# A change to a kernel

A Trainium2 kernel in raw Bass. Each change is traced through the code before it is run; then its result is given, and at the end why.

## The inputs

From the reference program:

~~~python
D_MODEL = 1024
BATCH = 1
SEQ = 512
DEPTH = 2
HEAD_DIM = 64
A_HEADS = 6
A_PATTERNS = ((128, 1), (512, 4), (2048, 16))
B_HEADS = 6
C_Q_HEADS = 6
C_KV_HEADS = 2
C_GROUP = C_Q_HEADS // C_KV_HEADS
C_WINDOW = 128
N_BRANCHES = 3
A_WIDTH = A_HEADS * HEAD_DIM
B_WIDTH = B_HEADS * HEAD_DIM
C_Q_WIDTH = C_Q_HEADS * HEAD_DIM
C_KV_WIDTH = C_KV_HEADS * HEAD_DIM
IN_SIZES = (A_WIDTH, A_WIDTH, A_WIDTH, B_WIDTH, B_WIDTH, B_WIDTH, B_HEADS,
            C_Q_WIDTH, C_KV_WIDTH, C_KV_WIDTH, N_BRANCHES * D_MODEL)
IN_COLS = sum(IN_SIZES)
BLOCK = 128
ROPE_THETA = 10000.0
RMS_EPS = 1e-6
NEG_INF = -1e30
PEER_HEADS = 8
PEER_DK = 256
PEER_DK_HALF = PEER_DK // 2
N_KEYS = 128
N_EXPERTS = N_KEYS * N_KEYS
PEER_TOPK = 16
PEER_CHUNK = 128
kernel_name = "hybrid_dilated_fox_swasink_peer"
_drawn_inputs = setup_inputs
def setup_inputs(seed: int = 0) -> dict:
    key = jax.random.key(seed)
    ks = jax.random.split(key, 18)
    f32 = jnp.float32
    def nrm(k, shape, scale):
        return jax.random.normal(k, shape, f32) * scale
    return {
        "x": nrm(ks[0], (BATCH, SEQ, D_MODEL), 1.0),
        "positions": jnp.broadcast_to(jnp.arange(SEQ, dtype=jnp.int32), (BATCH, SEQ)),
        "norm1_g": 1.0 + nrm(ks[1], (DEPTH, D_MODEL), 0.05),
        "w_in": nrm(ks[2], (DEPTH, D_MODEL, IN_COLS), D_MODEL ** -0.5),
        "b_forget": 2.0 + nrm(ks[3], (DEPTH, B_HEADS), 0.5),
        "sinks": nrm(ks[4], (DEPTH, C_Q_HEADS), 0.5),
        "b_gate": nrm(ks[5], (DEPTH, N_BRANCHES, D_MODEL), 0.1),
        "w_br_a": nrm(ks[6], (DEPTH, A_WIDTH, D_MODEL), A_WIDTH ** -0.5),
        "w_br_b": nrm(ks[7], (DEPTH, B_WIDTH, D_MODEL), B_WIDTH ** -0.5),
        "w_br_c": nrm(ks[8], (DEPTH, C_Q_WIDTH, D_MODEL), C_Q_WIDTH ** -0.5),
        "w_out": nrm(ks[9], (DEPTH, D_MODEL, D_MODEL), D_MODEL ** -0.5),
        "norm2_g": 1.0 + nrm(ks[10], (DEPTH, D_MODEL), 0.05),
        "peer_wq": nrm(ks[11], (DEPTH, D_MODEL, PEER_HEADS * PEER_DK), D_MODEL ** -0.5),
        "peer_k1": nrm(ks[12], (DEPTH, N_KEYS, PEER_DK_HALF), PEER_DK_HALF ** -0.5),
        "peer_k2": nrm(ks[13], (DEPTH, N_KEYS, PEER_DK_HALF), PEER_DK_HALF ** -0.5),
        "peer_u": nrm(ks[14], (DEPTH, N_EXPERTS, D_MODEL), D_MODEL ** -0.5),
        "peer_v": nrm(ks[15], (DEPTH, N_EXPERTS, D_MODEL), PEER_HEADS ** -0.5),
        "final_g": 1.0 + nrm(ks[16], (D_MODEL,), 0.05),
    }
def setup_inputs(seed=0):
    import zlib
    import numpy as np
    out = dict(_drawn_inputs(seed))
    spreads = {}
    factors = {'sinks': 5.131}
    for name, (base, spread) in spreads.items():
        noise = np.random.default_rng([zlib.crc32(name.encode()), seed]).standard_normal(out[name].shape)
        drawn = base * np.exp(spread * noise) if base else spread * noise
        out[name] = __import__('jax').numpy.asarray(drawn.astype(out[name].dtype))
    for name, factor in factors.items():
        out[name] = (out[name] * factor).astype(out[name].dtype)
    return out
~~~

## The kernel

This version passes the check below. Parts that the changes do not touch are left out, as marked.

~~~python
from contextlib import ExitStack
import numpy as np
import concourse.bass as bass
from concourse import mybir
ALU = mybir.AluOpType
ACT = mybir.ActivationFunctionType
F32 = mybir.dt.float32
F32R = mybir.dt.float32r
I32 = mybir.dt.int32
U32 = mybir.dt.uint32
AX = mybir.AxisListType
P = 128
T, D = 512, 1024
NT, NK = T // P, D // P
DH = 64
HEADS = 6
HP = HEADS // 2
TOPK = 16
PH = 8
# ... lines 20 to 22 left out
CW = 2048
KV_CHUNKS, KV_COLS = 2, 4 * DH
PROJ_CHUNKS, PROJ_COLS = 4, 226
# ... lines 26 to 28 left out
C_ATT, C_MRG, C_OUT, C_WQ, C_U, C_V = KV_CHUNKS + HP * PROJ_CHUNKS, NK * 3, 4, PH, 64, 64
P_MRG = C_ATT // 2
P_OUT = P_MRG + C_MRG // 2
P_WQ = P_OUT + C_OUT // 2
P_U = P_WQ + C_WQ // 2
P_V = P_U + C_U // 2
PAIRS = P_V + C_V // 2
# ... lines 36 to 41 left out
NG = NU // NT
LB = (4, 5, 2, 3)
LS = len(LB)
# ... lines 45 to 58 stand in the diff
PI_PARTS = (6.28125, 0.00193500518798828125, TWO_PI - 6.28125 - 0.00193500518798828125)
PI_BELOW = float(np.nextafter(np.float32(np.pi), np.float32(0)))
def wait_alone(eng, sem, value, passed):
    eng.wait_ge(sem, value)
    eng.sem_inc(passed, 1)
class Count:
    def __init__(self, sem):
        self.sem, self.n = sem, 0
    def __call__(self, ins):
        ins.then_inc(self.sem, 1)
        self.n += 1
        return self.n
class Chain:
    def __init__(self, eng, sem, before, per, passed=None):
        self.eng, self.sem, self.before, self.per, self.n = eng, sem, before, per, 0
        self.passed = passed
    def __call__(self, ins):
        self.n += 1
        ins.then_inc(self.sem, 1)
        if self.passed:
            wait_alone(self.eng, self.sem, self.before + self.n, self.passed)
        else:
            self.eng.wait_ge(self.sem, self.before + self.n)
    def end(self):
        assert self.n == self.per, (self.n, self.per)
def bc(ap, axis, n):
    ap = ap.unsqueeze(axis)
    shape = list(ap.shape)
    shape[axis] = n
    return ap.broadcast_to(shape)
def blocks(br, qi):
# ... lines 90 to 97 stand in the diff
        def sem(name):
            return ctx.enter_context(nc.semaphore(name))
        ps = [ctx.enter_context(nc.psum_tensor(f"bank{i}", [P, T], F32)) for i in range(8)]
        h = sb("h", [P, NT, D])
        xT_hi, xT_lo = sb("xT_hi", [P, NK, T], F32R), sb("xT_lo", [P, NK, T], F32R)
        raw = [sb(f"raw{s}", [P, CW]) for s in range(2)]
        hi = [sb(f"hi{s}", [P, CW], F32R) for s in range(2)]
        lo = [sb(f"lo{s}", [P, CW], F32R) for s in range(2)]
        ident, iota = sb("ident_sb", [P, P]), sb("iota_sb", [P, P])
# ... lines 107 to 137 left out
        acc, part = sb("acc", [P, T], to=merge), sb("part", [P, T], to=merge)
        xs = sb("xs", [P, NT, D], to=merge)
        merge.close()
        mixer.close()
# ... lines 142 to 160 stand in the diff
        far_of = far_of.rearrange("p (x n) -> p x n", x=4)
        idx_t = sb("idx_t", [P, NT, 2, P], to=find)
# ... lines 163 to 177 stand in the diff
        zeros_ready, rows_zeroed = sem("zeros_ready"), sem("rows_zeroed")
        h_done, square_link, rstd_link, xs_done, x_ps, x_hi, x_lo = (
            sem(n) for n in ("h_done", "square_link", "rstd_link", "xs_done", "x_ps", "x_hi", "x_lo"))
        kv_ev, kv_link, kv_copied = sem("kv_ev"), sem("kv_link"), sem("kv_copied")
        proj_ev, rope_link, heads_ps, heads_act, heads_dve = (
            sem(n) for n in ("proj_ev", "rope_link", "heads_ps", "heads_act", "heads_dve"))
        f_ps, f_x, f_act, f_link, cum_hi, cum_lo = (
            sem(n) for n in ("f_ps", "f_x", "f_act", "f_link", "cum_hi", "cum_lo"))
        s_ps, mx_link, lg_done, ex_done, den_link, pn_done, tr_done, pt_done, pv_done, o_hi, o_lo = (
            sem(n) for n in ("s_ps", "mx_link", "lg_done", "ex_done", "den_link", "pn_done", "tr_done",
                             "pt_done", "pv_done", "o_hi", "o_lo"))
        sig_done, gated, acc_link, mg_hi_done, mg_lo_done, out_ps, out_added = (
            sem(n) for n in ("sig_done", "gated", "acc_link", "mg_hi_done", "mg_lo_done", "out_ps", "out_added"))
# ... lines 191 to 199 stand in the diff
        prod_done, w_hi_done, w_done, y_ps = (
            sem(n) for n in ("prod_done", "w_hi_done", "w_done", "y_ps"))
        final_in, out_ready, stored = sem("final_in"), sem("out_ready"), sem("stored")
        CR = 2
# ... lines 204 to 210 left out
        @block.sync
        def _(sp):
            for dst, src in first_loads:
# ... lines 214 to 223 stand in the diff
                sp.wait_ge(out_ready, tt + 1)
                sp.dma_start(out[tt], xs[:, tt]).then_inc(stored, 16)
            sp.wait_ge(stored, 16 * NT)
        @block.gpsimd
        def _(pool):
# ... lines 229 to 237 stand in the diff
                for br in range(3):
                    link(pool.memset(qT[br][0][DH:P, :], 0.0))
                    link(pool.memset(qT[br][1][0:DH, :], 0.0))
                link(pool.memset(cum[:].bitcast(F32), 0.0))
                link.end()
                wait_alone(pool, kv_link, 6 * (l + 1), pool_passed)
                with pool.Fori(0, HP) as hp:
                    b = l * HP + hp
                    wait_alone(pool, o_lo, NG * b + 1, pool_passed)
                    for x, col in enumerate((0, V_COL[2])):
                        pool.tensor_copy(proj[:, :, col:col + P],
                                         kv[:].rearrange("p t m c d -> p t (m c d)")[:, :, bass.ds(hp * DH + 2 * x * P, P)]
                                         ).then_inc(kv_copied, 1)
# ... lines 251 to 304 stand in the diff
                act.wait_ge(raw_in[s], 16 * p + 16)
                act.wait_ge(w_used, 2 * p + s + 1)
                act.activation(hi[s][:], raw[s][:], ACT.Copy).then_inc(hi_done, 1)
            def ahead(p, s):
                split_hi(p + s, 1 - s)
            def tile(tt):
                return slice(tt * P, tt * P + P)
            act.sem_inc(q_ev, CR)
            act.sem_inc(sc_ev, CR)
# ... lines 314 to 320 stand in the diff
            act.activation(sin[:], sin[:], ACT.Sin)
            act.activation(cos[:], cos[:], ACT.Sin).then_inc(tables_ready, 1)
            def squares(q):
                act.activation(rms[:, 0:1], eps[:], ACT.Sqrt)
                link = Chain(act, square_link, 2 * NT * q, 2 * NT)
                for tt in range(NT):
                    act.wait_ge(h_done, NT * q + tt + 1)
                    link(act.activation(xs[:, tt], h[:, tt], ACT.Square, accum_out=ss[:, tt:tt + 1]))
                    link(act.activation(rms[:, tt:tt + 1], ss[:, tt:tt + 1], ACT.Sqrt, scale=1.0 / D, bias=eps[:, 0:1]))
                link.end()
            def x_split_hi(q):
# ... lines 332 to 338 stand in the diff
                x_split_hi(2 * l)
                act.wait_ge(consts_in, CONSTS)
                for s in range(KV_CHUNKS):
                    ahead(lp, s)
                act.wait_ge(w_used, 2 * lp + KV_CHUNKS + CR)
# ... lines 344 to 348 left out
                with act.Fori(0, HP) as hp:
# ... lines 350 to 375 left out
                    for u in range(NU + O_HI - NT + 1):
# ... lines 377 to 393 left out
                        if u >= O_HI and (u - O_HI) % NT == 0:
                            g = (u - O_HI) // NT
                            br, hh, _ = UNITS[4 * g]
                            rows = slice(hh * DH, hh * DH + DH)
# ... lines 398 to 416 left out
                def q_evac(n, s):
                    act.wait_ge(w_used, 2 * (lp + P_WQ) + n + 1 + CR)
                    act.wait_ge(sc_ps, l * PH + n + 1)
# ... lines 420 to 422 left out
                def s_evac(n, s):
                    act.wait_ge(sc_ps, l * PH + n + 1 + CR)
                    for half in range(2):
                        last = act.activation(scores[:, n, half], ps[4 + 2 * s + half][:].rearrange("p (a n) -> p a n", a=NT), ACT.Copy)
# ... lines 427 to 432 stand in the diff
                            split_hi(lp + P_WQ + j + 1, s)
                            q_evac(2 * j + s + 1, 1 - s)
                        s_evac(2 * j + s, s)
                with act.Fori(0, PH // 2 - 1) as j:
                    q_steps(j, False)
                q_steps(PH // 2 - 1, True)
                def gelu(j, s, which):
# ... lines 440 to 450 stand in the diff
                        act.wait_ge(shift_ready, l + 1)
                        act.activation(g_t[:], g_t[:], ACT.Exp).then_inc(exp_ready, 1)
                    gelu(st // 2, st % 2, 0)
# ... lines 454 to 482 stand in the diff
                    act.activation(w_hi[:, s], act_in[:, s], ACT.Copy).then_inc(w_hi_done, 1)
                with act.Fori(J_TAIL, C_U // 2) as j:
                    for s in range(2):
# ... lines 486 to 499 stand in the diff
        def _(dve):
            def split_lo(p, s):
                dve.wait_ge(hi_done, 2 * p + s + 1)
                dve.tensor_tensor(lo[s][:], raw[s][:], hi[s][:].bitcast(F32), ALU.subtract).then_inc(lo_done, 1)
            def ahead(p, s):
                split_lo(p + s, 1 - s)
            dve.sem_inc(lo_done, CR)
            dve.sem_inc(o_lo, 1)
            dve.sem_inc(gated, CR)
            dve.sem_inc(out_added, CR)
            dve.sem_inc(w_done, CR)
# ... lines 511 to 544 left out
            def o_split_lo(b, hp, g):
                br, hh, _ = UNITS[4 * g]
                rows = slice(hh * DH, hh * DH + DH)
# ... lines 548 to 552 left out
            found, looked = Count(topk_link), Count(look_link)
            for l in range(DEPTH):
                lp = l * PAIRS
# ... lines 556 to 643 left out
                with dve.Fori(0, NK // M_BLOCKS) as j:
                    for m in range(3 * M_BLOCKS):
# ... lines 646 to 649 left out
                        dst = acc if br == 0 else part
# ... lines 651 to 659 left out
                for n in range(C_OUT):
                    s = n % 2
                    ahead(lp + P_OUT + n // 2, s)
                    for tp in range(2):
                        dve.wait_ge(out_ps, 2 * (l * C_OUT + n) + tp + 1)
                        hv = h[:, 2 * tp:2 * tp + 2, n * 256:(n + 1) * 256]
                        last = dve.tensor_tensor(hv, hv, ps[4 + 2 * s + tp][:].rearrange("p (a c) -> p a c", a=2), ALU.add)
                        if n == C_OUT - 1:
                            last.then_inc(h_done, 2)
                    if n < C_OUT - 1:
                        last.then_inc(out_added, 1)
# ... lines 671 to 676 stand in the diff
                        at[r] = found(dve.max(v(r)[:, 0:8], src(r)))
                    for r in rows:
                        dve.wait_ge(topk_link, at[r])
# ... lines 680 to 682 left out
                    for r in rows:
                        dve.wait_ge(topk_link, at[r])
                        at[r] = found(dve.max(v(r)[:, 8:16], rest(r)))
                    for r in rows:
                        dve.wait_ge(topk_link, at[r])
# ... lines 688 to 720 left out
                def lookup(tt, half):
                    look = looks[:, half]
                    dve.wait_ge(look_link, looked.n)
                    if tt > 0:
                        dve.wait_ge(idx_done, 2 * (l * NT + tt) + half - 1)
                    looked(dve.tensor_tensor(look, bc(slot_of[:, half, tt * P:(tt + 1) * P], 2, TOPK),
                                             bc(iota[:, 0:TOPK], 1, P), ALU.is_equal))
                    dve.wait_ge(look_link, looked.n)
                    look4 = look.rearrange("p (h k) a -> p h k a", h=PH)
                    of_tile = top_i[:, tt, half].rearrange("p (h k) -> p h k", h=PH)
                    looked(dve.tensor_tensor(look4, look4, bc(of_tile, 2, TOPK), ALU.mult))
                    dve.wait_ge(look_link, looked.n)
                    dve.tensor_reduce(idx_t[:, tt, half], look, AX.X, ALU.add).then_inc(idx_done, 1)
# ... lines 734 to 739 stand in the diff
                        dve.wait_ge(look_link, looked.n)
# ... lines 741 to 790 stand in the diff
                dve.scalar_tensor_tensor(out=xs[:, tt], in0=h[:, tt], scalar=rstd[:, tt:tt + 1], in1=final_g,
                                         op0=ALU.mult, op1=ALU.mult).then_inc(out_ready, 1)
        @block.tensor
        def _(pe):
# ... lines 795 to 801 stand in the diff
                pe.wait_ge(lo_done, 2 * p + s + 1 + CR)
            def product(dst, a_, b_, first, last):
                pe.matmul(dst, a_[0], b_[0], start=first, stop=False)
                pe.matmul(dst, a_[0], b_[1], start=False, stop=False)
                return pe.matmul(dst, a_[1], b_[0], start=False, stop=last)
            def chunk(s, width, k):
                return [x[:, 0:k * width].rearrange("p (k c) -> p k c", k=k) for x in (hi[s], lo[s])]
            def at(pair, *ix):
                return [x[(slice(None), *ix)] for x in pair]
            xT = (xT_hi, xT_lo)
# ... lines 812 to 822 left out
            with pe.Fori(0, DEPTH) as l:
                lp = l * PAIRS
# ... lines 825 to 836 left out
                with pe.Fori(0, HP) as hp:
                    b = l * HP + hp
                    for c in range(PROJ_CHUNKS):
# ... lines 840 to 844 left out
                        for tt in range(NT):
                            dst = ps[4 + 2 * s + tt // 2][:, (tt % 2) * 256:(tt % 2) * 256 + PROJ_COLS]
# ... lines 847 to 864 left out
                    def logits(u):
# ... lines 866 to 868 left out
                        dst = ps[LB[u % LS]][:, 0:len(bl) * P]
# ... lines 870 to 927 left out
                for n in range(C_OUT):
# ... lines 929 to 932 left out
                    for tt in range(NT):
                        dst = ps[4 + 2 * s + tt // 2][:, (tt % 2) * 256:(tt % 2) * 256 + 256]
# ... lines 935 to 972 left out
                def experts(j, s, i, first=0, end=NK):
                    k = l * C_U + 2 * j + s
                    if first == 0:
                        if i == 0:
                            take(lp + P_U + j, s)
# ... lines 978 to 984 stand in the diff
                    for i in range(2):
                        experts(st // 2, st % 2, i)
                    tt = st - IDX_STEP
# ... lines 988 to 994 stand in the diff
                def gates_of(q, slot):
                    pe.wait_ge(oh_done, q + 1)
                    pe.wait_ge(g_ev, q + 1)
                    for r in range(G_TOK):
                        o = onehot[:, slot, r]
                        last = pe.matmul(ps[4 + slot][:, tile(r)], o[:, 1], o[:, 0], start=True, stop=True)
                    last.then_inc(g_ps, 1)
# ... lines 1002 to 1018 stand in the diff
                    for wp, vp in ((w_hi, 0), (w_hi, 1), (w_lo, 0)):
                        for nh in range(2):
                            last = pe.matmul(ps[2 * tt + nh][:], wp[:, s, i, tile(tt)], v[vp][:, 2 * i + nh],
                                             start=False, stop=False)
                    return last
                def v_steps(j, last_pair):
                    for s in range(2):
                        take(lp + P_V + j, s)
# ... lines 1027 to 1042 stand in the diff
                    last.then_inc(y_ps, 1)
def constants():
    t, s = np.arange(P)[:, None], np.arange(T)[None, :]
# ... lines 1046 to 1060 left out
def layout(x, positions, norm1_g, w_in, b_forget, sinks, b_gate, w_br_a, w_br_b, w_br_c, w_out, norm2_g,
           peer_wq, peer_k1, peer_k2, peer_u, peer_v, final_g):
    depth = w_in.shape[0]
    A = HEADS * DH
    at, n = {}, 0
    for name, size in (("qa", A), ("ka", A), ("va", A), ("qb", A), ("kb", A), ("vb", A), ("f", HEADS),
                       ("qc", A), ("kc", 2 * DH), ("vc", 2 * DH), ("gate", 3 * D)):
        at[name] = n
        n += size
    stream = np.zeros((depth * 2 * PAIRS, P, CW), np.float32)
    head = np.arange(DH)
    for l in range(depth):
# ... lines 1073 to 1078 left out
        for hp in range(HP):
            two = [2 * hp, 2 * hp + 1]
            cols = [at["f"] + np.array(two)]
# ... lines 1082 to 1084 left out
            cols = np.concatenate(cols)
            part = np.zeros((NK, P, PROJ_CHUNKS * PROJ_COLS), np.float32)
            part[:, :, :len(cols)] = w[:, :, cols]
            part = part.reshape(NK, P, PROJ_CHUNKS, PROJ_COLS).transpose(2, 1, 0, 3)
# ... lines 1089 to 1103 left out
    out = {
        "stream": stream,
        "x": x.reshape(NT, P, D).transpose(1, 0, 2),
# ... lines 1107 to 1112 stand in the diff
        "keysT": np.stack([peer_k1, peer_k2], axis=1).transpose(3, 0, 1, 2),
    }
    return {k: np.ascontiguousarray(v) for k, v in out.items()}
# ... lines 1116 to 1126 left out
~~~

## The check

Each version is built for the chip and then run in the instruction-level simulator with its race detector on. The run must end, and the outputs must be finite and agree with the reference within bounds. A version can fail by a data race, a semaphore race, a deadlock, NaN or inf, wrong values, a read of memory that it has not written, or a refusal by the build. The simulator fills memory that was never written with NaN and refuses most reads of bytes that still belong to an earlier tile.

## Change 1, to the kernel above

~~~diff
--- before.py
+++ after.py
@@ -45,14 +45,29 @@
 HB = (4, 5, 2, 3, 0, 1)
 NORM_AFTER, TURN_AFTER = 1, 2
 O_HI, O_LO = 8, 9
-FIND_STEPS = 14
-EXP_STEP, IDX_STEP = 7, 10
+FIND_STEPS = 12
+EXP_STEP, IDX_STEP = 7, 9
 NEAR, FAR = 4, 4
 CANDS = NEAR * TOPK + (TOPK - NEAR) * FAR
-G_STEPS, G_PER_STEP, G_TOK = 32, 4, 4
+NDT = NT - 1
+TD = NDT * P
+ROWED = NT - 1
+G_RING, G_PER_STEP, G_TOK = 4, 2, 4
+GROUPS = TD // G_TOK
+G_STEPS = GROUPS // G_PER_STEP
 J_G = FIND_STEPS // 2
 J_TAIL = J_G + G_STEPS // 2
-HALF = 64
+SLICE = 32
+SLICES = TD // SLICE
+SLICE_STEPS = SLICE // (G_TOK * G_PER_STEP)
+V_LOADS, I_PER_LOAD = 16, 8
+V_CHUNKS = C_V // V_LOADS
+NR = 8
+ROW_OPS = 2 * P
+U_ROWS_PER_STEP, V_ROWS_PER_PAIR = 2, 5
+U_ROW_OPS = U_ROWS_PER_STEP * (C_U - FIND_STEPS)
+FIRST_ROWS = 96
+FIRST_PAIR, REST_PAIR = 0, 7
 ZEROED = 7
 TWO_PI = 2 * np.pi
 ROUND = 1.5 * 2.0 ** 23
@@ -90,8 +105,8 @@
     return list(range(max(0, qi - 1) if br == 2 else 0, qi + 1))
 def build(nc, a, out):
     DEPTH = a["bgate"].shape[1]
-    act_d = nc.dram_tensor("act_d", (P, P, T), F32, kind="Internal").ap()
-    gate_d = nc.dram_tensor("gate_d", (T // HALF, P, P * HALF), F32, kind="Internal").ap()
+    act_d = nc.dram_tensor("act_d", (C_U, P, 2 * TD), F32, kind="Internal").ap()
+    gate_d = nc.dram_tensor("gate_d", (SLICES, P, P * SLICE), F32, kind="Internal").ap()
     with ExitStack() as ctx:
         def sb(name, shape, dt=F32, to=ctx):
             return to.enter_context(nc.sbuf_tensor(name, shape, dt))
@@ -142,19 +157,19 @@
         start = ExitStack()
         select_in = sb("select_in", [P, 2, P], to=start)
         start.close()
-        idx1T, idx2T = sb("idx1T", [P, T]), sb("idx2T", [P, T])
-        gT = sb("gT", [P, T])
-        onehot = sb("onehot", [P, G_PER_STEP, G_TOK, 2, P])
-        act_s = sb("act_s", [P, 2, 2, T])
+        idx1T, idx2T = sb("idx1T", [P, TD]), sb("idx2T", [P, TD])
+        gT = sb("gT", [P, TD])
+        act_s = sb("act_s", [P, 2, 2, TD])
+        x_row = sb("x_row", [P, D])
+        ids = sb("ids", [P, P], U32)
+        act_row, g_row, w_row = sb("act_row", [P, P]), sb("g_row", [P, P]), sb("w_row", [P, P])
         find = ExitStack()
-        scores = sb("scores", [P, PH, 2, NT, P], to=find)
         qhT = sb("qhT", [P, 2, 2, T], to=find)
         top_s, top_p = sb("top_s", [P, NT, P], to=find), sb("top_p", [P, NT, P], U32, find)
         top_i = sb("top_i", [P, NT, 2, P], U32, find)
         vals = sb("vals", [P, NT, 2, TOPK], to=find)
         left = sb("left", [P, NT, 2, P], to=find)
         cand, cand2 = sb("cand", [P, NT, CANDS], to=find), sb("cand2", [P, NT, CANDS], to=find)
-        looks = scores[:].rearrange("p h b t n -> p (h b t n)")[:, 0:2 * P * TOPK].rearrange("p (x s a) -> p x s a", x=2, a=TOPK)
         slot_of = left[:].rearrange("p t b n -> p (t b n)").bitcast(U32)
         slot_of = slot_of.rearrange("p (x n) -> p x n", x=2)
         far_of = qhT[:].rearrange("p s b t -> p (s b t)").bitcast(U32)
@@ -163,15 +178,20 @@
         g_t, g_sum = sb("g_t", [P, NT, P], to=find), sb("g_sum", [P, NT * PH], to=find)
         find.close()
         table = ExitStack()
-        gate_s = sb("gate_s", [P, 2, P, HALF], to=table)
+        gate_s = sb("gate_s", [P, 2, P, SLICE], to=table)
+        onehot = sb("onehot", [P, G_RING, G_TOK, 2, P], to=table)
+        rows = sb("rows", [P, NR, D], to=table)
+        scores = rows[:].rearrange("p r d -> p (r d)").rearrange("p (h b t n) -> p h b t n", h=PH, b=2, t=NT)
+        looks = rows[:, 0:NR // 2].rearrange("p r d -> p (r d)").rearrange("p (x s a) -> p x s a", x=2, a=TOPK)
         table.close()
         weigh = ExitStack()
-        act_in = sb("act_in", [P, 2, 2, T], to=weigh)
-        gate_in = sb("gate_in", [P, 2, T // HALF, 2, HALF], to=weigh)
-        w_hi, w_lo = sb("w_hi", [P, 2, 2, T], F32R, weigh), sb("w_lo", [P, 2, 2, T], F32R, weigh)
+        gate_in = sb("gate_in", [P, 2, SLICES, I_PER_LOAD, SLICE], to=weigh)
+        w_lo, w_hi = sb("w_lo", [P, 2, 2, TD], F32R, weigh), sb("w_hi", [P, 2, 2, TD], F32R, weigh)
+        act_in = sb("act_in", [P, 2, 2, TD], to=weigh)
         weigh.close()
         first_in, x_in, consts_in = sem("first_in"), sem("x_in"), sem("consts_in")
-        dve_passed, pool_passed = sem("dve_passed"), sem("pool_passed")
+        dve_passed, pool_passed, sp_passed, act_passed = (
+            sem(n) for n in ("dve_passed", "pool_passed", "sp_passed", "act_passed"))
         raw_in = [sem(f"raw_in{s}") for s in range(2)]
         hi_done, lo_done, w_used = sem("hi_done"), sem("lo_done"), sem("w_used")
         tables_link, tables_ready, angle_ready = sem("tables_link"), sem("tables_ready"), sem("angle_ready")
@@ -191,9 +211,12 @@
         q_ev, sc_ps, sc_ev = sem("q_ev"), sem("sc_ps"), sem("sc_ev")
         topk_link, look_link, shift_ready, exp_ready, idx_done, g_done, idx_ps, idx_ev = (
             sem(n) for n in ("topk_link", "look_link", "shift_ready", "exp_ready", "idx_done", "g_done", "idx_ps", "idx_ev"))
-        u0_ps, gelu0, gelu1, act_stored = sem("u0_ps"), sem("gelu0"), sem("gelu1"), sem("act_stored")
+        u0_ps, gelu0, gelu1 = sem("u0_ps"), sem("gelu0"), sem("gelu1")
+        norm_in, x_row_done, ids_done, row_done = (sem(n) for n in ("norm_in", "x_row_done", "ids_done", "row_done"))
+        row_gelu, row_weighed = sem("row_gelu"), sem("row_weighed")
+        rows_in = [sem(f"rows_in{r}") for r in range(NR)]
         act_out = [sem(f"act_out{s}") for s in range(2)]
-        oh_done, g_ps, g_ev, gate_free = sem("oh_done"), sem("g_ps"), sem("g_ev"), sem("gate_free")
+        oh_done, g_ps, g_ev = sem("oh_done"), sem("g_ps"), sem("g_ev")
         gate_out = [sem(f"gate_out{s}") for s in range(2)]
         gate_ld = [sem(f"gate_ld{s}") for s in range(2)]
         act_ld = [sem(f"act_ld{s}") for s in range(2)]
@@ -214,10 +237,49 @@
                 sp.dma_start(dst[:], src).then_inc(first_in, 16)
             for dst, src in x_loads:
                 sp.dma_start(dst[:], src).then_inc(x_in, 16)
-            with sp.Fori(0, DEPTH * PAIRS) as p:
+            def load_raw(p, s):
+                sp.wait_ge(lo_done, 2 * p + s + 1)
+                sp.dma_start(raw[s][:], a["stream"][2 * p + s]).then_inc(raw_in[s], 16)
+            for l in range(DEPTH):
+                lp, done = l * PAIRS, l * C_V
+                with sp.Fori(0, P_V) as j:
+                    for s in range(2):
+                        load_raw(lp + j, s)
+                def load_act(j, s):
+                    wait_alone(sp, act_out[s], 16 * (l * (C_U // 2) + j) + 16, sp_passed)
+                    sp.wait_ge(w_done, done + 2 * j + s + 1)
+                    sp.dma_start(act_in[:, s].rearrange("p i t -> p (i t)"), act_d[2 * j + s]).then_inc(act_ld[s], 16)
+                def load_gates(v, slot, first=False):
+                    cols = bass.ds(v * I_PER_LOAD * SLICE, I_PER_LOAD * SLICE)
+                    if not first:
+                        sp.wait_ge(prod_done, done + V_CHUNKS * v - V_CHUNKS)
+                    sp.dma_start(gate_in[:, slot].rearrange("p q i t -> p q (i t)"),
+                                 gate_d[:, :, cols].rearrange("q j f -> j q f")).then_inc(gate_ld[slot], 16)
+                def v_loads(v, slot, last=False):
+                    for c in range(V_CHUNKS):
+                        load_raw(lp + P_V + v * V_CHUNKS // 2 + c // 2, c % 2)
+                        load_act(v * V_CHUNKS // 2 + c // 2, c % 2)
+                        if c == 1 and not last:
+                            load_gates(v + 1, 1 - slot)
+                load_raw(lp + P_V, 0)
+                wait_alone(sp, g_ps, GROUPS * (l + 1) + G_RING, sp_passed)
+                load_act(0, 0)
+                load_raw(lp + P_V, 1)
+                load_act(0, 1)
                 for s in range(2):
-                    sp.wait_ge(lo_done, 2 * p + s + 1)
-                    sp.dma_start(raw[s][:], a["stream"][2 * p + s]).then_inc(raw_in[s], 16)
+                    wait_alone(sp, gate_out[s], 16 * (SLICES // 2) * (l + 1), sp_passed)
+                wait_alone(sp, g_ev, GROUPS * (l + 1) + G_RING, sp_passed)
+                for v in range(2):
+                    load_gates(v, v, first=True)
+                for c in range(2, V_CHUNKS):
+                    load_raw(lp + P_V + c // 2, c % 2)
+                    load_act(c // 2, c % 2)
+                v_loads(1, 1)
+                with sp.Fori(1, V_LOADS // 2 - 1) as v:
+                    v_loads(2 * v, 0)
+                    v_loads(2 * v + 1, 1)
+                v_loads(V_LOADS - 2, 0)
+                v_loads(V_LOADS - 1, 1, last=True)
             sp.wait_ge(lo_done, 2 * DEPTH * PAIRS + CR)
             sp.dma_start(final_g, a["final_g"]).then_inc(final_in, 16)
             for tt in range(NT):
@@ -229,9 +291,7 @@
             pool.memset(zero_r[:].bitcast(F32), 0.0).then_inc(zeros_ready, 1)
             for dst, src in loads:
                 pool.dma_start(dst[:], src).then_inc(consts_in, 16)
-            pool.sem_inc(act_stored, CR)
-            pool.sem_inc(gate_free, CR)
-            with pool.Fori(0, DEPTH) as l:
+            for l in range(DEPTH):
                 lp = l * PAIRS
                 wait_alone(pool, x_lo, NK * (2 * l) + NK, pool_passed)
                 link = Chain(pool, rows_zeroed, ZEROED * l, ZEROED, passed=pool_passed)
@@ -251,54 +311,21 @@
                 def split_lo(p, s):
                     pool.wait_ge(hi_done, 2 * p + s + 1)
                     pool.tensor_tensor(lo[s][:], raw[s][:], hi[s][:].bitcast(F32), ALU.subtract).then_inc(lo_done, 1)
-                def step(p, s, split=False):
-                    wait_alone(pool, gelu1, 2 * p[0] + s + 2, pool_passed)
-                    pool.dma_start(act_d[bass.ds(4 * p[1] + 2 * s, 2)].rearrange("i j t -> j i t"),
-                                   act_s[:, s]).then_inc(act_out[s], 16)
-                    if split:
-                        split_lo(lp + P_U + p[1] + 1, s)
-                    pool.wait_ge(act_out[s], 16 * p[0] + 16)
-                    pool.sem_inc(act_stored, 1)
+                wait_alone(pool, out_ps, 2 * l * C_OUT + 1, pool_passed)
+                pool.dma_start(x_row[:], a["norm_rows"][l]).then_inc(norm_in, 16)
                 wait_alone(pool, lo_done, 2 * (lp + P_WQ) + 1 + CR, pool_passed)
                 split_lo(lp + P_WQ, 1)
-                with pool.Fori(1, C_WQ // 2 + 1) as j:
+                with pool.Fori(1, C_WQ // 2 + J_G) as j:
                     for s in range(2):
                         split_lo(lp + P_WQ + j, s)
-                with pool.Fori(0, J_G - 1) as j:
-                    for s in range(2):
-                        step((l * (C_U // 2) + j, j), s, split=True)
-                for s in range(2):
-                    step((l * (C_U // 2) + J_G - 1, J_G - 1), s, split=s == 0)
-                def half_tiles(w, first):
-                    for sl in range(2):
-                        for st in range(4):
-                            j = w * 4 + sl * 2 + st // 2 + J_G
-                            step((l * (C_U // 2) + j, j), st % 2)
-                            if st == 1 and not (first and sl == 0):
-                                pool.wait_ge(gate_out[1 - sl], 16 * (l * 4 + w + sl))
-                                pool.sem_inc(gate_free, 1)
-                        wait_alone(pool, g_ev, (l * 8 + w * 2 + sl) * 16 + 16 + G_PER_STEP, pool_passed)
-                        pool.dma_start(gate_d[w * 2 + sl], gate_s[:, sl].rearrange("p i t -> p (i t)")).then_inc(gate_out[sl], 16)
-                half_tiles(0, True)
-                with pool.Fori(1, 4) as w:
-                    half_tiles(w, False)
-                def load_step(j, s):
-                    wait_alone(pool, w_done, 2 * (l * (C_V // 2) + j) + s + 1, pool_passed)
-                    pool.dma_start(act_in[:, s], act_d[bass.ds(4 * j + 2 * s, 2)].rearrange("i j t -> j i t")).then_inc(act_ld[s], 16)
-                    pool.dma_start(gate_in[:, s].rearrange("p h i t -> p h (i t)"),
-                                   gate_d[:, :, bass.ds((4 * j + 2 * s) * HALF, 2 * HALF)].rearrange("h j f -> j h f")).then_inc(gate_ld[s], 16)
-                with pool.Fori(J_TAIL, C_U // 2 - 1) as j:
-                    for s in range(2):
-                        step((l * (C_U // 2) + j, j), s)
-                pool.wait_ge(gate_out[1], 16 * (l * 4 + 4))
-                pool.sem_inc(gate_free, 1)
-                load_step(0, 0)
-                load_step(0, 1)
-                for s in range(2):
-                    step((l * (C_U // 2) + C_U // 2 - 1, C_U // 2 - 1), s)
-                with pool.Fori(1, C_V // 2) as j:
-                    for s in range(2):
-                        load_step(j, s)
+                split_lo(lp + P_U + J_G, 0)
+                wait_alone(pool, ids_done, l + 1, pool_passed)
+                for n in range(ROW_OPS):
+                    if n >= NR:
+                        wait_alone(pool, row_done, ROW_OPS * l + n - NR + 1, pool_passed)
+                    pool.indirect_dma_start(rows[:, n % NR], None, a["u_rows" if n < P else "v_rows"],
+                                            bass.IndirectOffsetOnAxis(ids[:, n % P:n % P + 1], 0)
+                                            ).then_inc(rows_in[n % NR], 16)
         @block.scalar
         def _(act):
             def split_hi(p, s):
@@ -314,7 +341,7 @@
             act.sem_inc(gelu0, 1)
             act.sem_inc(idx_ev, 1)
             act.sem_inc(gelu1, 1)
-            act.sem_inc(g_ev, G_PER_STEP)
+            act.sem_inc(g_ev, G_RING)
             act.wait_ge(first_in, 16 * len(first_loads))
             act.activation(select[:], select_in[:], ACT.Copy)
             act.wait_ge(angle_ready, 1)
@@ -332,7 +359,7 @@
                 for k in range(NK):
                     act.wait_ge(x_ps, NK * q + k + 1)
                     act.activation(xT_hi[:, k], ps[k][:], ACT.Copy, scale=norm_g[:, q, k:k + 1]).then_inc(x_hi, 1)
-            with act.Fori(0, DEPTH) as l:
+            for l in range(DEPTH):
                 lp = l * PAIRS
                 squares(2 * l)
                 split_hi(lp, 0)
@@ -427,6 +454,7 @@
                     last.then_inc(sc_ev, 1)
                 split_hi(lp + P_WQ, 1)
                 q_evac(0, 0)
+                wait_alone(act, x_row_done, l + 1, act_passed)
                 def q_steps(j, last_pair):
                     for s in range(2):
                         if not (last_pair and s == 1):
@@ -440,11 +468,16 @@
                     k = l * C_U + 2 * j + s
                     if which == 0:
                         act.wait_ge(u0_ps, k + 1)
-                        act.wait_ge(act_stored, k + 1)
-                        act.activation(act_s[:, s, 0], ps[0][:], ACT.Gelu).then_inc(gelu0, 1)
+                        if not (isinstance(j, int) and j == l == 0):
+                            act.wait_ge(act_out[s], 16 * (l * (C_U // 2) + j))
+                        act.activation(act_s[:, s, 0], ps[0][:, 0:TD], ACT.Gelu).then_inc(gelu0, 1)
                     else:
                         act.wait_ge(w_used, 2 * (lp + P_U + j) + s + 1 + CR)
-                        act.activation(act_s[:, s, 1], ps[1][:], ACT.Gelu).then_inc(gelu1, 1)
+                        act.activation(act_s[:, s, 1], ps[1][:, 0:TD], ACT.Gelu).then_inc(gelu1, 1)
+                def store_act(j, s):
+                    wait_alone(act, gelu0, l * C_U + 2 * j + s + 2, act_passed)
+                    act.wait_ge(gelu1, l * C_U + 2 * j + s + 2)
+                    act.dma_start(act_d[2 * j + s], act_s[:, s].rearrange("p i t -> p (i t)")).then_inc(act_out[s], 16)
                 for st in range(FIND_STEPS):
                     ahead(lp + P_U + st // 2, st % 2)
                     if st == EXP_STEP:
@@ -454,29 +487,34 @@
                     gelu(st // 2, st % 2, 1)
                     tt = st - IDX_STEP
                     if tt >= 0:
-                        act.wait_ge(idx_ps, l * NT + tt + 2)
+                        act.wait_ge(idx_ps, l * NDT + tt + 2)
                         act.activation(idx1T[:, tile(tt)], ps[2][:, 0:P], ACT.Copy)
                         act.activation(idx2T[:, tile(tt)], ps[2][:, P:2 * P], ACT.Copy)
                         act.activation(gT[:, tile(tt)], ps[2][:, 2 * P:3 * P], ACT.Copy).then_inc(idx_ev, 1)
+                    store_act(st // 2, st % 2)
                 def g_evac(w, sl, q):
-                    ht = l * 8 + w * 2 + sl
-                    act.wait_ge(g_ps, ht * 16 + q + 1 + G_PER_STEP)
-                    if q == 0:
-                        act.wait_ge(gate_free, ht + 1)
-                    src = ps[4 + q % G_PER_STEP][:].rearrange("p (t i) -> p i t", t=G_TOK)
-                    dst = gate_s[:, bass.ds(sl, 1), :, q * G_TOK:(q + 1) * G_TOK].rearrange("p o i t -> p (o i) t")
+                    n = l * GROUPS + (w * 2 + sl) * SLICE // G_TOK + q
+                    act.wait_ge(g_ps, n + 1 + G_RING)
+                    if q == 0 and not (isinstance(w, int) and w == l == 0):
+                        act.wait_ge(gate_out[sl], 16 * (l * SLICES // 2 + w))
+                    src = ps[4 + q % G_RING][:].rearrange("p (t i) -> p i t", t=G_TOK)
+                    dst = gate_s[:, sl, :, q * G_TOK:(q + 1) * G_TOK]
                     act.activation(dst, src, ACT.Copy).then_inc(g_ev, 1)
-                with act.Fori(0, 4) as w:
-                    with act.Fori(0, 2) as sl:
-                        for st in range(4):
-                            j, s = w * 4 + sl * 2 + st // 2 + J_G, st % 2
+                def g_slices(w):
+                    for sl in range(2):
+                        for st in range(SLICE_STEPS):
+                            j, s = J_G + (w * 2 + sl) * SLICE_STEPS // 2 + st // 2, st % 2
                             ahead(lp + P_U + j, s)
-                            g_evac(w, sl, 4 * st)
                             gelu(j, s, 0)
-                            g_evac(w, sl, 4 * st + 1)
-                            g_evac(w, sl, 4 * st + 2)
+                            g_evac(w, sl, 2 * st)
                             gelu(j, s, 1)
-                            g_evac(w, sl, 4 * st + 3)
+                            g_evac(w, sl, 2 * st + 1)
+                            store_act(j, s)
+                        act.wait_ge(g_ev, l * GROUPS + (w * 2 + sl + 1) * SLICE // G_TOK + G_RING)
+                        act.dma_start(gate_d[w * 2 + sl], gate_s[:, sl].rearrange("p i t -> p (i t)")).then_inc(gate_out[sl], 16)
+                g_slices(0)
+                with act.Fori(1, SLICES // 2) as w:
+                    g_slices(w)
                 def weights_hi(k, s):
                     act.wait_ge(prod_done, l * C_V + k + 1)
                     act.wait_ge(w_used, 2 * (lp + P_V) + k + 1)
@@ -486,14 +524,22 @@
                         ahead(lp + P_U + j, s)
                         gelu(j, s, 0)
                         gelu(j, s, 1)
+                        store_act(j, s)
                 weights_hi(0, 0)
-                def v_steps(j, last_pair):
+                def gelu_rows(first, end):
+                    act.wait_ge(row_done, ROW_OPS * l + end)
+                    act.activation(w_row[:, first:end], act_row[:, first:end], ACT.Gelu).then_inc(row_gelu, 1)
+                def v_steps(j, last_pair=False):
                     for s in range(2):
                         if not (last_pair and s == 1):
                             ahead(lp + P_V + j, s)
                             weights_hi(2 * j + s + 1, 1 - s)
-                with act.Fori(0, C_V // 2 - 1) as j:
-                    v_steps(j, False)
+                gelu_rows(0, FIRST_ROWS)
+                with act.Fori(0, REST_PAIR) as j:
+                    v_steps(j)
+                gelu_rows(FIRST_ROWS, P)
+                with act.Fori(REST_PAIR, C_V // 2 - 1) as j:
+                    v_steps(j)
                 v_steps(C_V // 2 - 1, True)
             squares(2 * DEPTH)
         @block.vector
@@ -671,6 +717,10 @@
                 dve.wait_ge(h_done, NT * (2 * l + 2))
                 dve.sem_inc(out_added, 1)
                 x_split_lo(2 * l + 1)
+                dve.wait_ge(norm_in, 16 * (l + 1))
+                dve.wait_ge(xs_done, NT * (2 * l + 2))
+                dve.tensor_tensor(x_row[:], x_row[:], xs[:, ROWED], ALU.mult).then_inc(x_row_done, 1)
+                dve.wait_ge(x_row_done, l + 1)
                 def top16(rows, src, v, i, rest):
                     at = {}
                     for r in rows:
@@ -734,6 +784,12 @@
                 for tt in range(NT):
                     lookup(tt, 0)
                     lookup(tt, 1)
+                    if tt == ROWED:
+                        dve.wait_ge(idx_done, 2 * NT * (l + 1))
+                        looked(dve.tensor_scalar(idx_t[:, tt, 0], idx_t[:, tt, 0], P * l, None, ALU.add))
+                        dve.wait_ge(look_link, looked.n)
+                        dve.scalar_tensor_tensor(out=ids[:], in0=idx_t[:, tt, 0], scalar=P, in1=idx_t[:, tt, 1],
+                                                 op0=ALU.mult, op1=ALU.add).then_inc(ids_done, 1)
                     if tt == 0:
                         dve.wait_ge(exp_ready, l + 1)
                         looked(dve.tensor_reduce(g_sum[:], g_, AX.X, ALU.add))
@@ -741,50 +797,72 @@
                         looked(dve.reciprocal(g_sum[:], g_sum[:]))
                         dve.wait_ge(look_link, looked.n)
                         dve.tensor_tensor(g_, g_, bc(g_sum[:], 2, TOPK), ALU.mult).then_inc(g_done, 1)
+                        dve.wait_ge(g_done, l + 1)
+                        dve.tensor_copy(g_row[:], g_t[:, ROWED])
+                def row_op(n):
+                    row, k = rows[:, n % NR], slice(n % P, n % P + 1)
+                    if n == 0:
+                        dve.wait_ge(idx_done, 2 * NT * (l + 1))
+                    dve.wait_ge(rows_in[n % NR], 16 * ((ROW_OPS * l + n) // NR + 1))
+                    if n < P:
+                        last = dve.tensor_tensor_reduce(row, row, x_row[:], 1.0, 0.0, ALU.mult, ALU.add, act_row[:, k])
+                    else:
+                        dve.wait_ge(row_done, ROW_OPS * l + n)
+                        last = dve.scalar_tensor_tensor(out=h[:, ROWED], in0=row, scalar=w_row[:, k], in1=h[:, ROWED],
+                                                        op0=ALU.mult, op1=ALU.add)
+                    last.then_inc(row_done, 1)
+                def weigh_rows(part, first, end):
+                    dve.wait_ge(row_gelu, 2 * l + part + 1)
+                    dve.tensor_tensor(w_row[:, first:end], w_row[:, first:end], g_row[:, first:end],
+                                      ALU.mult).then_inc(row_weighed, 1)
+                    dve.wait_ge(row_weighed, 2 * l + part + 1)
                 dve.wait_ge(lo_done, 2 * (lp + P_U + J_G) + 1 + CR)
-                wait_alone(dve, idx_ev, NT * (l + 1) + 1, dve_passed)
-                with dve.Fori(0, G_STEPS // 2) as it:
-                    for s in range(2):
-                        for b in range(G_PER_STEP):
-                            if b == 2:
-                                ahead(lp + P_U + J_G + it, s)
-                            q = it * 8 + s * 4 + b
-                            dve.wait_ge(g_ps, l * P + q + 1)
-                            for r in range(G_TOK):
-                                t = bass.ds(q * G_TOK + r, 1)
-                                o = onehot[:, b, r]
-                                dve.tensor_scalar(o[:, 0], iota[:], idx1T[:, t], gT[:, t], ALU.is_equal, ALU.mult)
-                                last = dve.tensor_scalar(o[:, 1], iota[:], idx2T[:, t], None, ALU.is_equal)
-                            last.then_inc(oh_done, 1)
-                with dve.Fori(J_TAIL, C_U // 2) as j:
-                    for s in range(2):
-                        ahead(lp + P_U + j, s)
-                def weigh_step(j, s):
-                    k = l * C_V + 2 * j + s
-                    dve.wait_ge(act_ld[s], 16 * (l * (C_V // 2) + j) + 16)
-                    dve.wait_ge(gate_ld[s], 16 * (l * (C_V // 2) + j) + 16)
-                    a_ = act_in[:, s].rearrange("p i (h t) -> p i h t", t=HALF)
-                    for i in range(2):
-                        last = dve.tensor_tensor(a_[:, i], a_[:, i], gate_in[:, s, :, i], ALU.mult)
-                    last.then_inc(prod_done, 1)
-                    dve.wait_ge(prod_done, k + 1)
+                wait_alone(dve, idx_ev, NDT * (l + 1) + 1, dve_passed)
+                for st in range(C_U - FIND_STEPS):
+                    p, s = lp + P_U + J_G + st // 2, st % 2
+                    for b in range(G_PER_STEP if st < G_STEPS else 0):
+                        q = st * G_PER_STEP + b
+                        dve.wait_ge(g_ps, l * GROUPS + q + 1)
+                        for r in range(G_TOK):
+                            t = slice(q * G_TOK + r, q * G_TOK + r + 1)
+                            o = onehot[:, q % G_RING, r]
+                            dve.tensor_scalar(o[:, 0], iota[:], idx1T[:, t], gT[:, t], ALU.is_equal, ALU.mult)
+                            last = dve.tensor_scalar(o[:, 1], iota[:], idx2T[:, t], None, ALU.is_equal)
+                        last.then_inc(oh_done, 1)
+                    ahead(p, s)
+                    for n in range(U_ROWS_PER_STEP):
+                        row_op(st * U_ROWS_PER_STEP + n)
+                def weigh_step(c):
+                    s, k, v = c % 2, l * C_V + c, l * V_LOADS + c // V_CHUNKS
+                    dve.wait_ge(act_ld[s], 16 * (k // 2 + 1))
+                    dve.wait_ge(gate_ld[v % 2], 16 * (v // 2 + 1))
+                    a_ = act_in[:, s].rearrange("p i (q t) -> p i q t", t=SLICE)
+                    i = 2 * (c % V_CHUNKS)
+                    g_in = gate_in[:, v % 2, :, i:i + 2].rearrange("p q i t -> p i q t")
+                    dve.tensor_tensor(a_, a_, g_in, ALU.mult).then_inc(prod_done, 1)
                     dve.wait_ge(w_hi_done, k + 1)
                     dve.tensor_tensor(w_lo[:, s], act_in[:, s], w_hi[:, s].bitcast(F32), ALU.subtract).then_inc(w_done, 1)
-                weigh_step(0, 0)
-                def v_steps(j, last_pair):
-                    for s in range(2):
-                        if not (last_pair and s == 1):
-                            ahead(lp + P_V + j, s)
-                            weigh_step(j + s, 1 - s)
-                with dve.Fori(0, C_V // 2 - 1) as j:
-                    v_steps(j, False)
-                v_steps(C_V // 2 - 1, True)
-                for tt in range(NT):
-                    dve.wait_ge(y_ps, NT * l + tt + 1)
+                weigh_step(0)
+                n = U_ROW_OPS
+                for c in range(C_V - 1):
+                    ahead(lp + P_V + c // 2, c % 2)
+                    weigh_step(c + 1)
+                    if c == 2 * FIRST_PAIR:
+                        weigh_rows(0, 0, FIRST_ROWS)
+                    if c == 2 * REST_PAIR:
+                        weigh_rows(1, FIRST_ROWS, P)
+                    while n < min(ROW_OPS, U_ROW_OPS + (c + 1) * V_ROWS_PER_PAIR // 2):
+                        row_op(n)
+                        n += 1
+                assert n == ROW_OPS
+                dve.wait_ge(row_done, ROW_OPS * (l + 1))
+                for tt in range(NDT):
+                    dve.wait_ge(y_ps, NDT * l + tt + 1)
                     for nh in range(2):
                         hv = h[:, tt, nh * T:(nh + 1) * T]
                         last = dve.tensor_tensor(hv, hv, ps[2 * tt + nh][:], ALU.add)
                     last.then_inc(h_done, 1)
+                dve.sem_inc(h_done, 1)
             dve.wait_ge(final_in, 16)
             for tt in range(NT):
                 row_scale(2 * DEPTH, tt)
@@ -795,7 +873,7 @@
             pe.sem_inc(w_used, CR)
             pe.sem_inc(sc_ps, CR)
             pe.sem_inc(idx_ps, 1)
-            pe.sem_inc(g_ps, G_PER_STEP)
+            pe.sem_inc(g_ps, G_RING)
             pe.wait_ge(x_in, 16 * len(x_loads))
             pe.wait_ge(zeros_ready, 1)
             def take(p, s):
@@ -978,7 +1056,7 @@
                         pe.wait_ge((gelu0, gelu1)[i], k + 1)
                     w = chunk(s, P, 2 * NK)
                     for kk in range(first, end):
-                        last = product(ps[i][:], at(w, i * NK + kk), at(xT, kk), kk == 0, kk == NK - 1)
+                        last = product(ps[i][:, 0:TD], at(w, i * NK + kk), at(xT, kk, slice(0, TD)), kk == 0, kk == NK - 1)
                     if end == NK:
                         last.then_inc(w_used if i else u0_ps, 1)
                 for st in range(FIND_STEPS):
@@ -988,7 +1066,7 @@
                     if tt >= 0:
                         pe.wait_ge(idx_done, 2 * (l * NT + tt) + 2)
                         pe.wait_ge(g_done, l + 1)
-                        pe.wait_ge(idx_ev, l * NT + tt + 1)
+                        pe.wait_ge(idx_ev, l * NDT + tt + 1)
                         pe.transpose(ps[2][:, 0:P], idx_t[:, tt, 0], ident[:])
                         pe.transpose(ps[2][:, P:2 * P], idx_t[:, tt, 1], ident[:])
                         pe.transpose(ps[2][:, 2 * P:3 * P], g_t[:, tt], ident[:]).then_inc(idx_ps, 1)
@@ -1002,17 +1080,16 @@
                 with pe.Fori(0, G_STEPS // 2) as it:
                     for s in range(2):
                         for i in range(2):
-                            for n in range(2):
-                                experts(J_G + it, s, i, n * NK // 2, (n + 1) * NK // 2)
-                                gates_of(l * P + it * 8 + s * 4 + 2 * i + n, 2 * i + n)
+                            experts(J_G + it, s, i)
+                            gates_of(l * GROUPS + it * 4 + s * 2 + i, s * 2 + i)
                 with pe.Fori(J_TAIL, C_U // 2) as j:
                     for s in range(2):
                         for i in range(2):
                             experts(j, s, i)
                 pe.wait_ge(gelu0, C_U * (l + 1) + 1)
                 pe.wait_ge(gelu1, C_U * (l + 1) + 1)
-                pe.wait_ge(g_ev, P * (l + 1) + G_PER_STEP)
-                for bank in range(8):
+                pe.wait_ge(g_ev, GROUPS * (l + 1) + G_RING)
+                for bank in range(2 * NDT):
                     pe.matmul(ps[bank][:], zero_r[:, 0:P], zero_r[:], start=True, stop=False)
                 def weighted(s, i, tt):
                     v = chunk(s, T, 4)
@@ -1027,16 +1104,16 @@
                         pe.wait_ge(w_done, l * C_V + 2 * j + s + 1 + CR)
                         if not (last_pair and s == 1):
                             for i in range(2):
-                                for tt in range(NT):
+                                for tt in range(NDT):
                                     last = weighted(s, i, tt)
                             last.then_inc(w_used, 1)
                 with pe.Fori(0, C_V // 2 - 1) as j:
                     v_steps(j, False)
                 v_steps(C_V // 2 - 1, True)
-                for tt in range(NT):
+                for tt in range(NDT):
                     weighted(1, 0, tt)
                     last = weighted(1, 1, tt)
-                    if tt == NT - 1:
+                    if tt == NDT - 1:
                         last.then_inc(w_used, 1)
                     for nh in range(2):
                         last = pe.matmul(ps[2 * tt + nh][:], zero_r[:, 0:P], zero_r[:], start=False, stop=True)
@@ -1107,6 +1184,9 @@
         "pos": positions.reshape(NT, P).T,
         "norm_g": norms.transpose(2, 0, 1),
         "final_g": np.broadcast_to(final_g, (P, D)),
+        "norm_rows": np.broadcast_to(norm2_g[:, None], (depth, P, D)),
+        "u_rows": peer_u.reshape(-1, D),
+        "v_rows": peer_v.reshape(-1, D),
         "bgate": b_gate.reshape(depth, 3, NK, P).transpose(3, 0, 2, 1).reshape(P, depth, 3 * NK),
         "bforget": b_forget.reshape(depth * HP, 2).T,
         "sink": np.broadcast_to(sinks.reshape(-1), (P, depth * HEADS)),
~~~

### Trace

1. Hunks in order.
- Constants: FIND_STEPS 12, IDX_STEP 9, NDT 3, TD 384, GROUPS 96, G_STEPS 48, J_G 6, J_TAIL 30, SLICES 12, ROW_OPS 256, U_ROW_OPS 104.
- DRAM: `act_d` and `gate_d` reshaped.
- SBUF: transposed index tiles cut to TD. New `x_row`, `ids`, `act_row`, `g_row`, `w_row`. `onehot` and `rows` in `table`, with `scores` and `looks` as views of `rows`. `weigh` reordered.
- Semaphores: `rows_in`, `row_done`, `row_gelu`, `row_weighed`, `norm_in`, `x_row_done`, `ids_done` come; `act_stored` and `gate_free` go.
- SP takes the act and gate loads; Pool loses them and gains 256 gathers a layer.
- ACT issues the stores, evacuates slices of 32 and applies Gelu to the row activations.
- DVE: `x_row`, `ids`, `row_op`, `weigh_rows`, an unrolled G phase, and the layer's end over three tiles plus `dve.sem_inc(h_done, 1)`.
- PE: 384 columns, six output banks. Layout: three row arrays.

2. Do the overlays hold? `find` and `table` share a base. `gate_s` is 2*128*32*4 = 32768 bytes, `onehot` 16384, `rows` 32768. `find` totals about 30.8 KB, which `gate_s` covers, so `scores` and `looks` in `rows` miss `find`. `scores` needs 8*2*4*128 = 8192 floats, exactly `rows`. In `weigh`, `gate_in` is 24576, then three tiles of 6144, ending at 43008, below `rows` at 49152. Rows therefore survive the V phase. `act_in` (36864 to 43008) lies on `onehot`, and SP first waits `g_ps` at `GROUPS * (l + 1) + G_RING`, when PE has read every one-hot. `gate_in` lies on `gate_s`, and both `gate_out` waits (16*6 per layer) precede it. Ordered.

3. SP loads. `w_done` starts at 2. Chunk c waits c+1, hence chunk c-2 weighed: right for two slots. Gate load v waits `prod_done` at 4v-4, so chunks of load v-2 are multiplied. First pass: loads 0 and 1, chunks 0 to 3. `v_loads(1)` fetches gates 2. The Fori covers v = 2 to 13, then 14 fetches 15. DVE's `gate_ld[v % 2]` target is 16*(v//2+1), which matches. Could SP block the chunk that it waits for? At c==1 of load v it waits 4v products, and chunks through 4v+1 are already loaded; no cycle there.

4. G phase rings. `g_ps` and `g_ev` start at 4. Group q uses slot q%4. PE waits `g_ev` q+1 (group q-4 evacuated), DVE waits `g_ps` q+1 (group q-4 multiplied), ACT waits n+5. Eight groups per slice keep the local q%4 equal to the global one. First q=0; middle q=48, slot 0; last q = 23*4+3 = 95, slot 3. Slice stores wait `g_ev` at 8 groups per slice plus 4; ACT refills a slot only after `gate_out[sl]` 16*(6l+w). At most one store per semaphore is in flight.

5. U activations. `gelu` waits `act_out[s]` 16*(32l+j), the previous store of that slot. `store_act` waits `gelu0` and `gelu1` at k+2, with both starting at 1. SP's load waits one increment more. The removed `act_stored` is thereby replaced by the store's own semaphore.

6. Index path. st 9, 10, 11 carry tt 0, 1, 2. `idx_ps` waits l*3+tt+2 from a start of 1, `idx_ev` l*3+tt+1; DVE waits 3(l+1)+1. Pool splits WQ pairs 1 to 3, U pairs 0 to 5 and chunk (6,0); DVE resumes at exactly that `lo_done`. The handover of counts agrees.

7. Gather. `ids` = (i1 + 128l)*128 + i2, below 32768, exact in fp32. The one-hot product puts idx2 on partitions and idx1 on columns, and half i of chunk c holds experts 128(2c+i)+j, so the numbering agrees. Pool waits `ids_done`, by which time `looks` has been reduced (`dve.wait_ge(idx_done, 2 * NT * (l + 1))`). From n=8, Pool waits `row_done` n-7, so op n-8 has released the slot. `rows_in` targets 16*((256l+n)//8+1), one gather per slot in flight.

8. Does the row chain cycle? U steps finish 52*2 = 104 ops, so ACT's wait for 96 passes. `weigh_rows(0)` comes after chunk 1; ACT runs `gelu_rows` before that chunk's weights. The second Gelu needs `row_done` 128: after c=9, 104+25 = 129. It precedes `weights_hi(15)`, which DVE wants at c=14. Good. Columns 96 and up are first read at n=224, long after c=14. By c=62 the bound is 104+157, above 256, so the assert holds. Updates of `h[:, ROWED]` each wait the previous `row_done`.

9. `x_row`. DVE waits `norm_in` and `xs_done`, multiplies, then waits `x_row_done`; ACT waits the same before `scores` is written. What mixer tile lies under `x_row` when Pool's DMA starts at the first `out_ps` is in left-out lines, so that stays open.

10. The layer's end. The lines are:
`dve.wait_ge(y_ps, NDT * l + tt + 1)`, two adds, `last.then_inc(h_done, 1)`, and after the loop `dve.sem_inc(h_done, 1)`.
Who keeps the lone increment behind the tile 2 add? At that point `h_done` is 8l+4 from earlier. Tiles 0, 1, 2 add one each on completion, and the lone one stands for tile 3. `row_done` for all 256 ops was awaited, so tile 3's data is ready. Between the tile 2 add and `sem_inc` there is no wait.
The Trainium skill's PSUM page states that semaphore operations run on the sequencer, which waits only for dispatch of earlier engine instructions, so such an increment can fire while they are in flight.

11. Follow it for l=0. Tiles 0 and 1 finished: `h_done` is 6. The tile 2 adds are issued, each streaming 512 fp32 columns from PSUM; the sequencer passes on and `sem_inc` makes 7. ACT in `squares(2)` waits `NT * q + tt + 1`: for tt=2 that is 8+3 = 11 by the q numbering. Recount: layer 0's start q=0 needs 4, so the initial load also counts; q=1 needs 8; layer 0's end runs 9 to 12. Hence the numbers shift: after tiles 0 and 1 it is 10, and the lone increment makes 11.

12. With 11, ACT's wait for tile 2 is met by the lone increment instead of tile 2's own. ACT then squares `h[:, 2]` while DVE still adds into it. The intended meeting is tile 2's increment; two different increments can meet one wait. The same occurs for l=1 before `squares(2 * DEPTH)`. The contrast in the kernel is `dve.wait_ge(h_done, NT * (2 * l + 2))` standing before `dve.sem_inc(out_added, 1)`; here no such wait stands. Nothing closes the suspicion.

13. Remaining places. PE zeroes banks 0 to 5, after `gelu0`, `gelu1` and `g_ev`; accumulation and the closing stop cover the same banks. `product` writes and ACT reads 384 columns. `w_row` parts are disjoint columns. `g_row` is copied after `g_done`, and later `g_ps` waits depend on later DVE increments. No further fault shows.

14. Weighing. The rings, overlays, load order and row schedule close by count. The unordered `sem_inc` on `h_done` is the one printed line left open, and it exists on every run because both increments are always there. It should be reported as an ambiguous semaphore wait, with a race on `h[:, 2]` as its consequence. The remaining doubts are whether the simulator orders that increment behind the add, and what lies under `x_row`. The forecast is a semaphore race at the end of the first layer.

Verdict before the run: it fails with a semaphore race (chance of passing: 27 in 100).

### Result

The version failed with a semaphore race.

~~~text
SemaphoreRace: DVE (I-10986) increments semaphore 117:h_done from 11 to 12 and is not ordered after Activation (I-5270)'s wait for it >= 9, which can be met by DVE (I-10979) (incremented it to 9) and also by this update: on hardware the wait may pass after either.
~~~

## Trying a fix

Steps 10 to 12 found it: the bare `dve.sem_inc(h_done, 1)` is DVE I-10986, 11 to 12. The message names tile 0's wait, >= 9, met by I-10979's 8 to 9. The repair must order the lone increment behind all three add increments.

~~~diff
--- before.py
+++ after.py
@@ -863,4 +863,5 @@
                         last = dve.tensor_tensor(hv, hv, ps[2 * tt + nh][:], ALU.add)
                     last.then_inc(h_done, 1)
+                dve.wait_ge(h_done, NT * (2 * l + 2) + NDT)
                 dve.sem_inc(h_done, 1)
             dve.wait_ge(final_in, 16)
~~~

The new wait asks for 11 in layer 0 and 19 in layer 1, exactly the counts after the three adds. The lone increment then follows every increment that ACT's waits count, and the total stays 12 and 20. The wait needs only DVE's own earlier adds, so it cannot deadlock. The remaining risk is a hidden fault after this point, such as `xs` being written over `w_hi` or `w_lo` while PE reads them; it likely does not occur. Chance of passing: 80 in 100.

The patched version passed the check.

The run confirms the cause and the patch: the new wait holds the lone increment behind all three tiles' adds, and the check passes; the patched version was not run on a chip. This cures the fault and keeps the whole change. DVE's sequencer gives up running ahead of the tile 2 add at a layer's end. The forecast's doubt about `xs` over `w_hi` or `w_lo` guessed at left-out placement; the run reported nothing there.

## Why change 1 failed

The deciding rule is in the Trainium skill's PSUM page: an increment attached to an engine instruction fires on its completion, while one that the sequencer executes by itself can fire with earlier engine instructions still in flight. An increment that a wait did not count, but that can meet it in place of one it counted, is safe only if ordered after that wait or after the increments it counted. The earlier kernel attached an increment to each of its four tiles' adds. On a chip ACT could square half-added rows (not run).

The trace in hindsight. The forecast was right, and by the real cause. Step 10 decided it: nothing orders the lone `sem_inc` behind the adds.

Step 10, "`h_done` is 8l+4 from earlier": it is 8l+8, since `dve.wait_ge(h_done, NT * (2 * l + 2))` has already passed. Step 11, "`h_done` is 6" and "`sem_inc` makes 7": the values are 10 and 11, as that step's own recount gives.

Step 12 followed the wait for 11 on tile 2. That exposure is real, but the message names tile 0's wait, because the increment may overtake all three tiles' adds.

The result settles step 14's doubt whether the simulator orders the increment behind the add: it does not. Step 9's doubt over bytes under `x_row` rested on left-out lines; the patched version has the same placement and passed.

To carry over. When a tile drops out of a loop whose instructions signal each tile, check that its make-up count is ordered after the loop's own increments, as when it rides on the completion of the loop's last instruction or waits for the loop's own counts, or that it is ordered after the waits those increments meet; a bare `sem_inc` after the loop can be counted before the loop's own increments.
